# A change to a kernel

A Trainium2 kernel in raw Bass. Each change is traced through the code before it is run; then its result is given, and at the end why.

## The inputs

From the reference program:

~~~python
D_MODEL = 1024
BATCH = 1
SEQ = 256
DEPTH = 1
D_RNN = D_MODEL
RNN_BLOCKS = 16
RNN_BLOCK_W = D_RNN // RNN_BLOCKS
CONV_W = 4
LRU_C = 8.0
HEAD_DIM = 64
N_Q_HEADS = D_MODEL // HEAD_DIM
N_KV_HEADS = 4
GQA_GROUP = N_Q_HEADS // N_KV_HEADS
WINDOW = 128
ATTN_BLOCK = WINDOW
ROPE_THETA = 10000.0
Q_W = N_Q_HEADS * HEAD_DIM
KV_W = N_KV_HEADS * HEAD_DIM
D_FF = 4 * D_MODEL
PLE_DIM = 256
NORM_EPS = 1e-6
IN_WIDTHS = [D_RNN, D_RNN, Q_W, KV_W, KV_W, D_MODEL, D_MODEL]
IN_TOTAL = int(sum(IN_WIDTHS))
SPLIT_IDX = [int(v) for v in np.cumsum(IN_WIDTHS)[:-1]]
CHUNK = 64
Q_BLOCK = 128
MLA_HEADS = 8
Q_LORA = 384
KV_LORA = 256
NOPE_DIM = 64
ROPE_DIM = 32
V_DIM = 64
POOL_WIDTH = 512
POOL_WINDOWS = (2, 4, 8, 16)
N_POOL_GROUPS = len(POOL_WINDOWS)
POOL_GROUP_DIM = POOL_WIDTH // N_POOL_GROUPS
MEM_LEN = 256
MEM_HEADS = 4
MEM_HEAD_DIM = D_MODEL // MEM_HEADS
N_GROUPS = 4
EXPERTS_PER_GROUP = 8
N_EXPERTS = N_GROUPS * EXPERTS_PER_GROUP
EXPERT_FF = 256
TOP_K = 2
def setup_inputs(seed=0):
    out = dict(first_inputs(seed))
    for name, value in second_inputs(seed + 1).items():
        if name != "x":
            out[name + "_2"] = value
    return out
def setup_inputs(seed=0):
    import zlib
    import numpy as np
    out = dict(_drawn_inputs(seed))
    spreads = {}
    factors = {'g_mix': 4.034,
     'conv_b': 2.882,
     'b_rg': 8.0,
     'b_ig': 8.0,
     'q_gain': 5.504,
     'k_gain': 8.0,
     'sinks': 4.079,
     'g_ple': 8.0,
     'mix_norm_g_2': 6.359,
     'q_norm_g_2': 8.0,
     'kv_norm_g_2': 8.0,
     'xattn_norm_g_2': 8.0,
     'mem_norm_g_2': 8.0,
     'ffn_norm_g_2': 2.837,
     'b_router_group_2': 34.766,
     'b_router_expert_2': 12.628,
     'final_norm_g_2': 7.957}
    for name, (base, spread) in spreads.items():
        noise = np.random.default_rng([zlib.crc32(name.encode()), seed]).standard_normal(out[name].shape)
        drawn = base * np.exp(spread * noise) if base else spread * noise
        out[name] = __import__('jax').numpy.asarray(drawn.astype(out[name].dtype))
    for name, factor in factors.items():
        out[name] = (out[name] * factor).astype(out[name].dtype)
    return out
~~~

## The kernel

This version passes the check below. Parts that the changes do not touch are left out, as marked.

~~~python
from contextlib import ExitStack
import numpy as np
import concourse.bass as bass
from concourse import mybir
ALU = mybir.AluOpType
ACT = mybir.ActivationFunctionType
AXX = mybir.AxisListType.X
F = mybir.dt.float32
R = mybir.dt.float32r
I32 = mybir.dt.int32
S = 256
D = 1024
NRAW = 4
# ... lines 14 to 25 left out
CONSTS = [("ident", 128), ("mask1", 384), ("mask2", 384), ("rope", 128), ("inv", 16), ("order", 36),
# ... lines 27 to 33 left out
def constants():
    at, n = offsets(CONSTS)
    c = np.zeros((128, n), np.float32)
    c[:, at["ident"]:at["ident"] + 128] = np.eye(128, dtype=np.float32)
# ... lines 38 to 67 left out
def plan_units():
# ... lines 69 to 79 left out
    mat("w_xkv_2", (0,), 1024, [(512 * b, 512) for b in range(4)])
# ... lines 81 to 104 left out
            for r in range(4):
                u.append((("moe_in", p, r), [(("w_exp_gate_2", "w_exp_up_2")[r // 2], 2 * p, r % 2, 2, 0, 1024, 0)]))
        else:
            for k in range(2):
                u.append((("moe_out", p, k), [("w_exp_down_2", 2 * p, k, 2, 0, 1024, 0)]))
    return u
GROUPS = ([("x", 0), ("x", 1), ("qkv", 0), ("qkv", 1), ("qkv", 2), ("g", 0), ("g", 1)] + [("gates", b) for b in range(4)] +
          [("w_rnn_proj", 0), ("w_rnn_proj", 1)] + [("w_xkv_2", b) for b in range(4)] +
          [("w_attn_proj", 0), ("w_attn_proj", 1), ("w_out", 0), ("w_out", 1)] + [("w_up", b) for b in range(8)] +
          [("p", 0), ("w_ple_proj", 0), ("w_ple_proj", 1), ("w_ple_gate", 0), ("w_ple_gate", 1)] + [("lat", b) for b in range(3)] +
          [("w_q_up_2", 0), ("w_q_up_2", 1), ("w_kv_up_2", 0), ("w_kv_up_2", 1)] + [("gates2", b) for b in range(4)] +
          [ ("w_pool_branch_2", 0), ("w_pool_branch_2", 1), ("w_attn_branch_2", 0), ("w_attn_branch_2", 1),
           ("w_mix_out_2", 0), ("w_mix_out_2", 1), ("w_xq_2", 0), ("w_xq_2", 1), ("w_xo_2", 0), ("w_xo_2", 1), ("router", 0)])
TURNS = [("x", 8), ("mem", 8), ("m", 8), ("mlp", 8), ("p", 2), ("ple", 8), ("mix2", 8), ("q", 3), ("k", 2), ("m2", 8), ("xa", 8),
         ("ffn", 8)]
# ... lines 120 to 126 stand in the diff
     "cols_mm", "cols", "lam", "lam_exp", "xr0", "mem_rs", "xc0", "xc", "gate_mm", "gate_a", "rnn_u", "rnn_m", "rnn_root",
     "gelu_sq", "gelu_q", "gelu_t", "gelu", "scan", "rnn_y", "y_hi", "y_lo", "tables", "qk_sq", "qk_sum", "rq", "k_scaled",
     "rope_d", "rope", "mem_scaled", "kq_mm", "kq_T", "sc_mm", "sc_add", "negmax", "expd", "sk", "sk_exp",
     "prob", "pt_mm", "pt", "val_mm", "o_hi", "o_lo", "merged", "const_r", "hid_sq", "hid_hi", "hid_lo", "down_half",
     "mlp_x", "ple_x", "zt", "pooled", "pool_mm", "pool_hi", "pool_lo", "cs_arg", "cs", "krope2", "qrope2", "kc",
     "t2_mm", "t2", "xs_mm", "xmax", "xexp", "xprob", "xt_mm", "xt", "xv_mm", "xo_hi", "xo_lo", "xs_scaled", "logits",
     "route_e", "mask_d", "xo_first", "rank_mm", "root", "sums", "flag", "rank", "weights", "xn_hi", "xn_lo",
     "sel", "cs_w", "ch_mm", "ch", "g_mm", "g_x", "rise_t", "rise_g", "ht_mm", "ht", "half_mm", "yy_hi", "yy_lo", "spread",
     "xt_sum", "h_weighted", "out_x", "out_a", "out_y"])
SEQ = S
def starts(rows):
    return offsets(rows)[0]
def build(nc, A, out):
    with ExitStack() as ctx:
        S = {k: ctx.enter_context(nc.semaphore(f"s_{k}")) for k in SEMAPHORES}
        PE, ACTE, DVE, POOL, SP = nc.tensor, nc.scalar, nc.vector, nc.gpsimd, nc.sync
        def sb(name, n, dt=F):
            return ctx.enter_context(nc.sbuf_tensor(name, [128, n], dt))
        RAW = [sb(f"raw{i}", SLOT) for i in range(NRAW)]
        X = sb("X", 2048)
        S0 = sb("S0", 2048)
        S1 = sb("S1", 2048)
        KW = sb("KW", 512)
        PC = sb("PC", 137)
        ROW = sb("ROW", 256)
        CAT, CN = offsets(CONSTS)
        CT = sb("CT", CN)
        NR = sb("NR", 128)
        SM = sb("SM", 768)
        early = ExitStack()
        def sbe(name, n, dt=F, stack=early):
            return stack.enter_context(nc.sbuf_tensor(name, [128, n], dt))
        GA = sb("GA", 2048)
        GB = sb("GB", 2048)
        BT = sb("BT", 2304)
        RA = sb("RA", 2080)
        RB = sb("RB", 2048)
        RC = sb("RC", 2048)
        RDK = sb("RDK", 2048)
        RD, KT = RDK[:, 0:1024], RDK[:, 1024:2048]
        TH, TL = [sbe("th0", 2048, R), 0], [sbe("tl0", 2048, R), 0]
        WH = [sbe(f"wh{i}", SLOT, R) for i in range(NW)]
        WL = [sbe(f"wl{i}", SLOT, R) for i in range(NW)]
        TH[1], TL[1] = sbe("th1", 2048, R), sbe("tl1", 2048, R)
# ... lines 171 to 173 left out
        PB = [ctx.enter_context(nc.psum_tensor(f"pb{i}", [128, 512], F)) for i in range(8)]
        def v3(t, a, n, off=0):
            return t[:, off:off + a * n].rearrange("p (a n) -> p a n", a=a)
# ... lines 177 to 179 left out
        ident = cst("ident", 128)
        PCOL = {**starts(ROWS1), **{k: v + 120 for k, v in starts(ROWS2).items()}, "g_mix": 129}
        def col(name, c):
            o = PCOL[name] + c
            return PC[:, o:o + 1]
        small_at = [0]
        def small(n):
            o = small_at[0]
            small_at[0] += n
            assert small_at[0] <= 768, small_at
            return SM[:, o:o + n]
        units = plan_units()
        U = {key: i for i, (key, _) in enumerate(units)}
        NU = len(units)
        NUD = U["moe_in", 0, 0]
# ... lines 195 to 201 stand in the diff
            return i % NRAW if i < NUD else (MFIRST + MSLOTS)[i - NUD] if i < NUD + NF else MSLOTS[(i - NUD - NF) % NM]
        def landing(i):
            return S[f"raw_{ {'y0': 'th', 'y1': 'tl'}.get(slot(i), slot(i)) }"]
        landed, total = [], {}
        for i, (_, parts) in enumerate(units):
            at = landing(i).name
            total[at] = total.get(at, 0) + 16 * len(parts)
            landed.append(total[at])
        def shape_of(i):
            _, parts = units[i]
            return parts[0][3], sum(p[5] for p in parts)
        GN = {key: n for n, key in enumerate(GROUPS)}
        def banks_of(key):
            return (6, 7) if GN[key] % 2 else (4, 5)
        def evicted(key, n=2):
# ... lines 217 to 226 left out
        rb = small(36)
# ... lines 228 to 245 left out
        rs_of = {name: small(2) for name in ("mlp", "ple", "mix2", "xa", "ffn")}
        rs_of["qk"] = small(4)
        rs_of["q"], rs_of["k"] = rs_of["qk"][:, 0:2], rs_of["qk"][:, 2:4]
        s2_of = {name: small(2) for name in ("mlp", "ple", "mix2", "xa", "ffn")}
# ... lines 250 to 254 left out
        Xv = v3(X, 2, 1024)
# ... lines 256 to 304 left out
        def raw_of(i):
            kc, w = shape_of(i)
            return RAW[i % NRAW][:, 0:kc * w]
# ... lines 308 to 313 left out
        def load(i):
            _, parts = units[i]
            kc, w = shape_of(i)
            flat = FLAT[slot(i)]
            dst = v3(flat, kc, w)
            m = i - NUD
            if m >= NF + NM:
                SP.wait_ge(S["used"], i - NM + 1)
            elif m >= 0 and slot(i) == "rd":
                SP.wait_ge(S["used"], U["gates2", 3, 1] + 1)
            elif m >= 0 and slot(i) in ("ga", "gb", "bt"):
                SP.wait_ge(S["turn_mm"], TB_["m2"] + 8)
            elif m >= 0 and slot(i) in ("th", "tl"):
                SP.wait_ge(S["used"], U["w_xq_2", 1, 1] + 1)
            elif m >= 0 and slot(i) in ("ra", "rc"):
                SP.wait_ge(S["xs_mm"], 4)
            elif m >= 0 and slot(i) == "rb":
# ... lines 331 to 337 stand in the diff
                    SP.wait_ge(landing(first), landed[first])
            elif m >= 0:
                SP.wait_ge(S["lo"], NUD - NRAW + late_slots.index(slot(i)))
            elif i >= NRAW:
                if i == NRAW:
                    SP.wait_ge(S["used"], 1)
                else:
                    SP.wait_ge(S["lo"], i - NRAW)
            for (name, lead, r0, n, c0, cw, at) in parts:
                if name == "w_exp_down_2":
                    src = A[name][0, lead:lead + 2, 128 * r0:128 * r0 + 128, :].rearrange("e p n -> p e n")
                    d = v3(flat, 2, 1024)
                elif name.startswith("w_exp"):
                    src = A[name][0, lead:lead + 2].rearrange("e (p r k) n -> p r e (k n)", r=2, k=4)[:, r0]
                    d = v3(flat, 2, 1024)
                elif name.startswith("w_router"):
                    src = A[name][0].rearrange("(k p) n -> p k n", p=128)
                    d = dst[:, :, at:at + cw]
                elif name == "w_in":
# ... lines 357 to 368 left out
        def sp_main():
# ... lines 370 to 378 left out
            load(2)
            load(3)
            load(4)
            for j, name in enumerate(("w_rg", "w_ig")):
                w = A[name][0].rearrange("(c h) i j -> h i c j", h=2)
                for h in range(2):
                    SP.wait_ge(S["blocks_0"], 1)
                    SP.dma_start(BLOCKS[64 * h:64 * h + 64, j, :, 64 * h:64 * h + 64], w[h]).then_inc(S["d_bd"], 16)
            load(5)
            SP.dma_start(CT[:, 128:CN], A["const"][:, 128:CN]).then_inc(S["d_const"], 16)
            for dst, src in ((gq, A["q_gain"][0]), (gk, A["k_gain"][0]), (snk, A["sinks"][0]),
                             (rb[:, 0:4], A["b_router_group_2"][0]), (rb[:, 4:36], A["b_router_expert_2"][0])):
                SP.dma_start(dst, src.partition_broadcast(128)).then_inc(S["d_bcast"], 16)
            for i in range(6, NUD):
                load(i)
# ... lines 394 to 400 stand in the diff
                load(i)
        def pe_weights(i):
            if i == 1:
                PE.wait_ge(S["lo_half"], 1)
            else:
                PE.wait_ge(S["lo"], i)
            kc, w = shape_of(i)
            return v3(WH[i % NW], kc, w), v3(WL[i % NW], kc, w), kc
        def pe_raw(i):
            PE.wait_ge(landing(i), landed[i])
            return FLAT[slot(i)]
        def pe_mm3(o, lh, ll, rh, rl, start, stop):
            PE.matmul(o, lh, rh, start=start, stop=False, skip_group_check=True)
            PE.matmul(o, lh, rl, start=False, stop=False, skip_group_check=True)
            return PE.matmul(o, ll, rh, start=False, stop=stop, skip_group_check=True)
# ... lines 416 to 471 left out
        def ffn_turned(c):
            if c in (4, 6):
                return S["turn_lo"], TB_["ffn"] + c // 2 - 1
            return S["turn_hi"], TB_["ffn"] + (c + 1 if c < 4 else c // 2 + 3)
        def pe_turn(name, src, chunks, banks=(0, 1, 2, 3), step=1, ready=None, free=None):
            for c in chunks:
# ... lines 478 to 482 left out
                elif free is not None:
                    for f in free(b):
                        PE.wait_ge(*f)
                for t in range(2):
                    x = src[:, t, 128 * c:128 * c + 128] if step == 1 else src[:, t, c:128 * step:step]
                    m = PE.transpose(PB[b][:, 128 * t:128 * t + 128], x, ident)
                m.then_inc(S["turn_mm"], 1)
        def pe_row(rs, b):
            for t in range(2):
                m = PE.matmul(PB[b][:, 128 * t:128 * t + 128], rs[:, t:t + 1].to_broadcast([128, 128]), ident, start=True, stop=True,
# ... lines 493 to 504 left out
        def pe_turn_k():
            PE.wait_ge(S["rope"], 8)
            for j in range(2):
                for c in range(2):
                    for t in range(2):
                        h = 2 * j + c
                        m = PE.transpose(PB[2 + j][:, c * 256 + t * 128:c * 256 + t * 128 + 128], KD[:, t, 128 * h:128 * h + 128], ident)
                m.then_inc(S["kq_mm"], 1)
        def pe_turn_q(j):
            b = 2 + j % 2
            PE.wait_ge(S["kq_T"], j + 1)
            for c in range(2):
                for t in range(2):
                    m = PE.transpose(PB[b][:, c * 256 + t * 128:c * 256 + t * 128 + 128],
                                     QK[:, t, (2 * j + c) * 128:(2 * j + c) * 128 + 128], ident)
            m.then_inc(S["kq_mm"], 1)
        def pe_scores(n):
            if n == 0:
                PE.wait_ge(S["kq_T"], 6)
            else:
                PE.wait_ge(S["sc_add"], 4 * n)
# ... lines 526 to 538 left out
        def pe_scores2(n, two):
            for i in (2 * two, 2 * two + 1):
                h, b = heads_of(n)[i], i % 2
                if i >= 2:
                    PE.wait_ge(S["sc_add"], 4 * n + i - 1)
                elif n == 5:
                    PE.wait_ge(S["sc_add"], 4 * (n - 1) + 3 + i)
# ... lines 546 to 548 left out
        def pe_turn_probs(n, two, scored=0):
            SS = SSV[n].rearrange("p (h n) -> p h n", h=4)
            if two == 0:
                PE.wait_ge(S["prob"], 2 * n + 2)
            if scored:
                PE.wait_ge(S["sc_add"], scored)
            for i in (2 * two, 2 * two + 1):
                b = i % 2
                if i == 0 and n not in (0, 4):
                    PE.wait_ge(S["pt"], 4 * n - 1)
                if i >= 2:
                    PE.wait_ge(S["pt"], 4 * n + i - 1)
                for j in range(3):
                    m = PE.transpose(PB[b][:, 128 * j:128 * j + 128], SS[:, i, 128 * j:128 * j + 128], ident)
                m.then_inc(S["pt_mm"], 1)
        def pe_values(n):
            heads = list(zip(heads_of(n), AREA[n], (0, 0, 256, 256)))
# ... lines 566 to 571 stand in the diff
                                 start=start, stop=stop, skip_group_check=True)
            for h, PT, c0 in heads:
                part(h, PT, c0, 0, 0, c0 == 0, True)
            for h, PT, c0 in heads:
                part(h, PT, c0, 0, 1, False, False)
            for h, PT, c0 in heads:
                part(h, PT, c0, 1, 1, False, True).then_inc(S["val_mm"], 1)
        def pe_down(b):
            for r in range(2):
                i = U["w_down", b, r]
                hi, lo, _ = pe_weights(i)
                if r == 0:
                    PE.wait_ge(S["hid_lo"], 2 * b + 2)
                if b == 0 and r == 0:
                    PE.wait_ge(S["turn_lo"], TB_["mlp"] + 8)
# ... lines 587 to 603 left out
        def pe_turn2(q, src):
# ... lines 605 to 611 left out
            for h in range(8):
# ... lines 613 to 615 left out
                for t in range(2):
                    m = PE.transpose(PB[bank][0:96, 256 * (h % 2) + 128 * t:256 * (h % 2) + 128 * t + 128], src(t, h), ident)
                if h % 2:
                    m.then_inc(S["t2_mm"], 1)
        def pe_m_scores(h):
# ... lines 621 to 624 left out
            elif h == 0:
# ... lines 626 to 632 left out
        def pe_m_turn(h):
# ... lines 634 to 637 left out
            for mt in range(2):
                for t in range(2):
                    m = PE.transpose(PB[2][:, 256 * mt + 128 * t:256 * mt + 128 * t + 128],
                                     E[:, 256 * t + 128 * mt:256 * t + 128 * mt + 128], ident)
# ... lines 642 to 653 left out
        def pe_main():
# ... lines 655 to 661 left out
            for c in range(8):
                if c >= 4:
                    PE.wait_ge(*copied(c - 4))
                for t in range(2):
                    m = PE.transpose(PB[c % 4][:, 128 * t:128 * t + 128], v3(X, 2, D)[:, t, c:1024:8], ident)
# ... lines 667 to 671 left out
            for b in range(2):
# ... lines 673 to 677 left out
                if b == 0:
                    PE.wait_ge(S["d_rows"], 224)
                    PE.wait_ge(S["turn_lo"], TB_["x"] + 8)
                    PE.transpose(PB[0][:, 0:112], S0[0:112, 0:128], ident[0:112, 0:112]).then_inc(S["cols_mm"], 1)
                    PE.wait_ge(S["cols_mm"], 1)
                    PE.transpose(PB[0][:, 128:137], S0[0:9, 128:256], ident[0:9, 0:9]).then_inc(S["cols_mm"], 1)
# ... lines 684 to 698 left out
            def turn_mem(*chunks):
                if chunks[0] == 0:
                    PE.wait_ge(S["mem_scaled"], 2)
                pe_turn("mem", v3(RB, 2, D), chunks, banks=(2, 3), free=lambda b: [(S["sc_add"], 4)])
# ... lines 703 to 721 left out
            for b in range(4):
                for r in range(2):
                    if b < 2:
                        pe_features(("w_xkv_2", b), r, 2, 0, turned("mem") if b == 0 else None, at_xkv[b, r])
                    else:
                        pe_tokens(("w_xkv_2", b), r, 2, 0, 0, 512, None, at_xkv[b, r])
# ... lines 728 to 774 left out
            def row_mix2():
                PE.wait_ge(*scaled("mix2"))
                PE.wait_ge(S["turn_lo"], TB_["mix2"] + 8)
                pe_row(rs_of["mix2"], 0)
# ... lines 779 to 825 left out
            at_xo = {(0, 0): {2: lambda: pe_m_scores(2), 3: lambda: pe_m_scores(3)},
                     (1, 0): {0: lambda: pe_m_turn(2), 2: lambda: pe_m_turn(3), 3: lambda: pe_m_values(2), 5: lambda: pe_m_values(3)},
                     (0, 1): {},
                     (1, 1): {3: lambda: turn_x("ffn", "w_xo_2", range(4), free=lambda b: [(S["xo_lo"], 4), (S["xexp"], 8)])}}
# ... lines 830 to 836 left out
            def router(chunks):
                for k in chunks:
                    PE.wait_ge(*ffn_turned(k))
                    m = PE.matmul(PB[b0][64 * (k % 2):64 * (k % 2) + 36, 0:256], v3(RAW[ROUTER % NRAW], 8, 36)[:, k, :], chunk(S1, k),
# ... lines 841 to 846 left out
            for t in range(2):
                PE.wait_ge(*evicted(("w_xo_2", 1), t + 1))
                for c in range(4, 8):
                    if t == 0:
                        PE.wait_ge(*ffn_turned(c - 4))
                    m = PE.transpose(PB[c % 4][:, 128 * t:128 * t + 128], v3(X, 2, D)[:, t, 128 * c:128 * c + 128], ident)
# ... lines 853 to 862 left out
            def pe_warm(n):
                for _ in range(n):
                    PE.matmul(PB[0][:, 0:256], ident, cst("upper", 256), start=True, stop=True, skip_group_check=True)
# ... lines 866 to 885 left out
        def act_turn(name, chunks, gain, which, scale=1.0, c0=0, banks=(0, 1, 2, 3), free=None):
# ... lines 887 to 943 left out
        def act_gelu_square(j):
# ... lines 945 to 948 left out
            elif j == 1:
# ... lines 950 to 1012 left out
        def act_main():
# ... lines 1014 to 1127 left out
            def act_xkv(b):
                act_done(("w_xkv_2", b), 1)
                if b < 2:
                    act_copy_pair(("w_xkv_2", b), lambda h: RA[:, (4 * b + 2 * h) * 256:(4 * b + 2 * h) * 256 + 512])
                else:
                    act_copy_pair(("w_xkv_2", b), lambda t: MV[:, t, 512 * (b - 2):512 * (b - 2) + 512])
            act_unit("w_xkv_2", 0, 0)
            act_probs(0, 0)
            act_unit("w_xkv_2", 0, 1)
            act_probs(0, 1)
            act_exps(1, 0)
            for n in (1, 2, 3):
                act_xkv(n - 1)
                act_values(n - 1, (S["used"], U["w_rnn_proj", 1, 1] + 1) if n == 1 else None)
                act_unit("w_xkv_2", n, 0)
# ... lines 1143 to 1145 left out
                act_unit("w_xkv_2", n, 1)
# ... lines 1147 to 1150 left out
            for b in range(2):
                for r in range(2):
# ... lines 1153 to 1155 left out
                    if (b, r) == (1, 0):
                        ACTE.wait_ge(S["merged"], 2)
                        act_turn("m", range(4), None, 0, scale=0.5, free=[(S["used"], U["w_xkv_2", 3, 1] + 1)])
# ... lines 1159 to 1254 left out
            for b in range(2):
                act_done(("w_q_up_2", b), 0)
                ACTE.wait_ge(*scaled("qk"))
                for t in range(2):
                    ACTE.activation(QM[:, t, 384 * b:384 * b + 384], PB[banks_of(("w_q_up_2", b))[t]][:, 0:384], ACT.Copy,
                                    scale=rs_of["q"][:, t:t + 1]).then_inc(evicted(("w_q_up_2", b))[0], 1)
            for b in range(2):
# ... lines 1262 to 1264 left out
                for t in range(2):
                    ACTE.activation(KC[:, t, 4 * b:4 * b + 4, 0:64], i[t][:, :, 0:64], ACT.Copy,
                                    scale=rs_of["k"][:, t:t + 1]).then_inc(S["kc"], 1)
                for t in range(2):
                    ACTE.activation(VM[:, t, 4 * b:4 * b + 4, :], i[t][:, :, 64:128], ACT.Copy,
                                    scale=rs_of["k"][:, t:t + 1]).then_inc(evicted(("w_kv_up_2", b))[0], 1)
# ... lines 1271 to 1342 left out
            def act_ffn(chunks):
                for c in chunks:
                    ACTE.wait_ge(S["turn_mm"], TB_["ffn"] + c + 1)
# ... lines 1346 to 1353 left out
            act_seed(s2_of["ffn"], D)
# ... lines 1355 to 1359 left out
            ACTE.wait_ge(*scaled("ffn"))
            for t in range(2):
                ACTE.activation(XN4[0][:, t], by_chunks[:, t], ACT.Copy, scale=rs_of["ffn"][:, t:t + 1]).then_inc(S["xn_hi"], 1)
# ... lines 1363 to 1366 left out
        def pool_main():
# ... lines 1368 to 1375 left out
            POOL.memset(SEL0[:, :].bitcast(F).rearrange("p (a n) -> p a n", n=64)[:, :, CAP:64], 0.0).then_inc(S["zero"], 1)
# ... lines 1377 to 1382 left out
        def dve_lo(i):
# ... lines 1384 to 1386 left out
            DVE.tensor_tensor(lo_of(i), raw_of(i), hi_of(i).bitcast(F), ALU.subtract).then_inc(S["lo"], 1)
        def dve_unit(*key):
            dve_lo(U[key] + NW - 1)
# ... lines 1390 to 1447 left out
        def dve_turn(name, chunks, gain, which, scale=1.0, c0=0, banks=(0, 1, 2, 3)):
            for c in chunks:
                DVE.wait_ge(S["turn_hi"], TB_[name] + c + 1)
                DVE.scalar_tensor_tensor(chunk(TL[which], c0 + c), PB[banks[c % len(banks)]][:, 0:256], col(gain, c) if gain else scale,
                                         chunk(TH[which], c0 + c).bitcast(F), ALU.mult, ALU.subtract).then_inc(S["turn_lo"], 1)
# ... lines 1453 to 1492 left out
        def dve_rnn_lo(j):
            DVE.wait_ge(S["y_hi"], j + 1)
            DVE.tensor_tensor(chunk(TL[1], 2 * j, 2), chunk(RB, 2 * j, 2), chunk(TH[1], 2 * j, 2).bitcast(F),
# ... lines 1496 to 1522 left out
        def dve_masked(n):
# ... lines 1524 to 1526 left out
            for b, (i, w, o) in enumerate(((0, 256, 128), (1, 256, 128), (0, 128, 0), (1, 128, 0))):
                DVE.wait_ge(S["sc_mm"], 4 * n + b + 1)
                DVE.tensor_tensor(SS[:, i::2, o:o + w], v3(PB[b], 2, w), cst("mask1", w, o).unsqueeze(1).to_broadcast([128, 2, w]),
                                  ALU.add).then_inc(S["sc_add"], 1)
        def dve_masked2(n, two):
# ... lines 1532 to 1534 left out
            for i in (2 * two, 2 * two + 1):
                DVE.wait_ge(S["sc_mm"], 4 * n + i + 1)
                DVE.tensor_tensor(SS[:, i], PB[i % 2][:, 0:384], cst("mask2", 384), ALU.add).then_inc(S["sc_add"], 1)
        def dve_max(n):
            SS, w = SSV[n].rearrange("p (h n) -> p h n", h=4), W[n % 2]
            mx, nm, h0 = w["mx"], w["nm"], heads_of(n)[0]
            DVE.wait_ge(S["sc_add"], 4 * n + 4)
# ... lines 1542 to 1573 left out
        def dve_values(n):
            c = DST[n] + heads_of(n)[0] // 2
            DVE.wait_ge(S["o_hi"], 2 * n + 2)
            DVE.tensor_tensor(chunk(TL[1], c, 2), PB[3][:, :], chunk(TH[1], c, 2).bitcast(F), ALU.subtract).then_inc(S["o_lo"], 2)
# ... lines 1578 to 1657 left out
        def dve_rope2_k():
# ... lines 1659 to 1667 left out
            for t in range(2):
                DVE.tensor_scalar(KC[:, t, :, 64:96], k_[:, t].unsqueeze(1).to_broadcast([128, 8, 32]), rs_of["mix2"][:, t:t + 1], None,
# ... lines 1670 to 1686 left out
        def dve_m_values(h):
            DVE.wait_ge(S["xo_hi"], h + 1)
            DVE.tensor_tensor(TL[1][:, 512 * h:512 * h + 512], PB[3][:, :], TH[1][:, 512 * h:512 * h + 512].bitcast(F),
                              ALU.subtract).then_inc(S["xo_lo"], 1)
        SQ_OF = {"x": "x", "mlp": "w_out", "ple": "mlp", "mix2": "ple", "q": "q", "k": "k", "xa": "w_mix_out_2", "ffn": "w_xo_2"}
# ... lines 1692 to 1716 left out
        def dve_route():
            L3 = v3(L, 2, 36)
            DVE.wait_ge(S["logits"], 2)
            DVE.wait_ge(*scaled("ffn"))
            b1 = banks_of(("router", 0))[1]
            for t in range(2):
                DVE.scalar_tensor_tensor(L3[:, t], PB[b1][:, 36 * t:36 * t + 36], rs_of["ffn"][:, t:t + 1], rb, ALU.mult,
# ... lines 1724 to 1771 left out
            def low(t, r):
                DVE.wait_ge(S["xn_hi"], t + 1)
                hi, lo = [x[:, t, 2 * r:2 * r + 2] for x in XN4]
                DVE.scalar_tensor_tensor(lo, by_chunks[:, t, 2 * r:2 * r + 2], rs_of["ffn"][:, t:t + 1], hi.bitcast(F), ALU.mult,
# ... lines 1776 to 1779 left out
            DVE.scalar_tensor_tensor(rank, PB[1][:, 0:64], 1.0, MK[:, :].bitcast(F), ALU.add, ALU.mult).then_inc(S["rank"], 1)
# ... lines 1781 to 1807 left out
        def dve_main():
# ... lines 1809 to 1812 left out
            for n, c in enumerate((4, 6, 0, 2)):
                DVE.wait_ge(S["turn_hi"], 2 * n + 2)
                DVE.tensor_tensor(chunk(TL[0], c, 2), chunk(S1, c, 2), chunk(TH[0], c, 2).bitcast(F), ALU.subtract).then_inc(S["turn_lo"], 2)
            for h in range(2):
                DVE.wait_ge(S[("hi_half", "hi")[h]], 1)
                a = slice(256 * h, 256 * h + 256)
                DVE.tensor_tensor(v3(WL[1], 4, 512)[:, :, a], v3(RAW[1], 4, 512)[:, :, a], v3(WH[1], 4, 512)[:, :, a].bitcast(F),
# ... lines 1820 to 1953 left out
            dve_rnn_lo(3)
            dve_unit("w_rnn_proj", 0, 0)
            dve_masked(0)
            dve_unit("w_rnn_proj", 0, 1)
            dve_max(0)
            dve_turn("mem", range(4), "mem_norm_g_2", 0, banks=(2, 3))
            dve_gated("w_rnn_proj", 1, 0, GA)
            dve_unit("w_rnn_proj", 1, 0)
            dve_turn("mem", range(4, 8), "mem_norm_g_2", 0, banks=(2, 3))
            dve_unit("w_rnn_proj", 1, 1)
            dve_masked(1)
            dve_probs(0)
            dve_max(1)
            dve_unit("w_xkv_2", 0, 0)
            dve_gated("w_rnn_proj", 1, 1, GA)
# ... lines 1969 to 1979 stand in the diff
                    if (b, r) == (0, 0):
                        dve_values(3)
                    dve_unit("w_attn_proj", b, r)
                    if (b, r) == (1, 0):
                        dve_turn("m", range(4), None, 0, scale=0.5)
                dve_gated("w_attn_proj", 1, b, GB, into=GA)
            for b in range(2):
                for r in range(2):
                    dve_unit("w_out", b, r)
                    if (b, r) == (0, 0):
                        dve_turn("m", range(4, 8), None, 0, scale=0.5)
                    if (b, r) == (1, 0):
                        dve_turn("mlp", range(4), "g_mlp", 0)
                dve_resid("w_out", b)
            for b in range(9):
                if b < 8:
# ... lines 1996 to 1999 left out
                    if b == 1:
                        dve_scale("mlp", ssq["w_out"], D, rs_of["mlp"],
                                  lambda: DVE.tensor_tensor(mlp_rs2, rs_of["mlp"], rs_of["mlp"], ALU.mult))
                    for h in range(2):
# ... lines 2004 to 2008 left out
                        DVE.tensor_tensor(chunk(TL[1], c0, 2), s, chunk(TH[1], c0, 2).bitcast(F), ALU.subtract).then_inc(S["hid_lo"], 1)
# ... lines 2010 to 2026 left out
            dve_scale("ple", ssq["mlp"], D, rs_of["ple"], lambda: DVE.tensor_scalar(ple_hrs, rs_of["ple"], 0.5, None, ALU.mult))
            for b in range(2):
# ... lines 2029 to 2033 left out
                for t in range(2):
                    g, ee, xx = [x[:, t, 512 * b:512 * b + 512] for x in (GT, EB, Xv)]
# ... lines 2036 to 2043 left out
            dve_scale("mix2", ssq["ple"], D, rs_of["mix2"], lambda: DVE.tensor_scalar(mix_hrs, rs_of["mix2"], 0.5, None, ALU.mult))
# ... lines 2045 to 2056 left out
            dve_then(DVE.tensor_tensor(rs2, rs_of["mix2"], rs_of["mix2"], ALU.mult))
# ... lines 2058 to 2061 left out
            dve_rsqrt(rs_of["qk"], [(ssq["q"], 384), (ssq["k"], 256)])
            dve_after()
            DVE.tensor_tensor(v3(rs_of["qk"], 2, 2), v3(rs_of["qk"], 2, 2), rs_of["mix2"].unsqueeze(1).to_broadcast([128, 2, 2]),
# ... lines 2065 to 2083 left out
            for g in range(4):
                DVE.wait_ge(S["pool_hi"], g // 2 * 2 + 2)
                DVE.scalar_tensor_tensor(chunk(TL[1], g), PB[2 + g // 2][:, 256 * (g % 2):256 * (g % 2) + 256], col("pool_scale_2", g),
                                         chunk(TH[1], g).bitcast(F), ALU.mult, ALU.subtract).then_inc(S["pool_lo"], 1)
# ... lines 2088 to 2114 left out
            def xa_factors():
                dve_then(DVE.tensor_scalar(xa_rs, rs_of["xa"], 0.0625, None, ALU.mult))
                return DVE.tensor_scalar(xa_nrs, rs_of["xa"], -0.0625, None, ALU.mult)
# ... lines 2118 to 2120 left out
            dve_scale("xa", ssq["w_mix_out_2"], D, rs_of["xa"], xa_factors)
# ... lines 2122 to 2138 left out
            dve_resid("w_xo_2", 0)
            dve_unit("w_xo_2", 1, 1)
            dve_resid("w_xo_2", 1, "xo_first")
            for c in (4, 6):
                DVE.wait_ge(S["turn_mm"], TB_["ffn"] + c + 1)
                DVE.tensor_scalar(chunk(S1, c), PB[c % 4][:, 0:256], col("ffn_norm_g_2", c), None, ALU.mult).then_inc(S["turn_lo"], 1)
            DVE.wait_ge(S["square"], SQ["w_xo_2"] + 4)
            s4 = ssq["w_xo_2"].rearrange("p (t b) -> p t b", t=2)
            DVE.tensor_tensor(s2_of["ffn"], s4[:, :, 0], s4[:, :, 1], ALU.add).then_inc(S["sums"], 1)
            DVE.wait_ge(S["sums"], 1)
            dve_rsqrt_seeded(rs_of["ffn"], s2_of["ffn"], D, 2)
            dve_route()
        NP = NE // 2
        LAST67 = max(n for n in range(len(GROUPS)) if n % 2)
        LAST45 = max(n for n in range(len(GROUPS)) if n % 2 == 0)
# ... lines 2154 to 2165 stand in the diff
            sp_branch()
            def gather_after(p):
                return p // PS + 1 if p % PS == PS - 1 and p + 1 < NP else 0
            def gather_bank(q, k):
                return PB[(6, 7, 2, 3, 0, 1, 6, 7)[k] if q == 0 else (6, 7, 4 + (PS * q - 1) % 2)[k % 3]]
            def rise_bank(p):
                return PB[4 + p % 2]
            def choose_bank(p):
                return PB[(3, 0, 1, 2)[p]] if p < 4 else rise_bank(p)
            def down_bank(p, h):
                return PB[(4 if p == NP - 1 else 6) + h]
            def selected(q, t=1):
                return S["sel"], 2 * q + t + 1
            def pe_choose(p):
                q, b = p // PS, choose_bank(p)
# ... lines 2181 to 2196 left out
            def pe_gather(q, k, parts=(0, 1)):
# ... lines 2198 to 2200 left out
                elif q > 0 and k == 0:
# ... lines 2202 to 2206 left out
                elif q > 0 and k == 2:
                    PE.wait_ge(S["ht"], PS * q)
                elif q > 0:
# ... lines 2210 to 2240 left out
            def pe_turn_hidden(p):
                PE.wait_ge(S["rise_g"], p + 1)
                for f in range(2):
                    m = PE.transpose(rise_bank(p)[:, 128 * f:128 * f + 128], HS[p % 2][:, 128 * f:128 * f + 128], ident)
                m.then_inc(S["ht_mm"], 1)
            def pe_down(p):
                for k in range(2):
                    w = pe_raw(U["moe_out", p, k]).rearrange("p (e n) -> p e n", e=2)
                    if k == 0:
# ... lines 2250 to 2253 left out
                        elif 0 < p < NP - 1:
                            PE.wait_ge(S["yy_lo"], 2 * p)
                    for h in range(2):
                        for j in range(2):
                            m = PE.matmul(down_bank(p, h)[64 * j:64 * j + 64, :], HT[p % 2][:, 128 * k + 64 * j:128 * k + 64 * j + 64],
# ... lines 2259 to 2261 left out
                        elif k == 1:
                            m.then_inc(S["half_mm"], 1)
            def pe_spread(p):
# ... lines 2265 to 2270 left out
                for t in range(2):
                    for h in range(2):
                        for i in range(2):
                            m = PE.matmul(PB[2 * t + h][:, :], SET[p % 4][:, 128 * t:128 * t + 128], YY[p % 2][i][:, 512 * h:512 * h + 512],
                                          start=(p == 0 and i == 0), stop=False, skip_group_check=True)
                m.then_inc(S["spread"], 1)
            def pe_last_spread():
                p = NP - 1
                for h in range(2):
                    PE.wait_ge(S["yy_lo"], 2 * p + h + 1)
                    for t in range(2):
                        for i in range(2):
                            m = PE.matmul(PB[2 * t + h][:, :], SET[p % 4][:, 128 * t:128 * t + 128], YY[p % 2][i][:, 512 * h:512 * h + 512],
# ... lines 2284 to 2333 left out
            def act_choose(p):
# ... lines 2335 to 2338 left out
                ACTE.activation(v3(SET[p % 4], 2, 128), b[:, 0:384].rearrange("p (t n) -> p t n", t=2)[:, :, 0:128],
# ... lines 2340 to 2346 left out
            def act_sparse():
                for i in range(2):
                    ACTE.activation(IW[:, 320 * i:320 * i + 128], ident, ACT.Copy).then_inc(S["const_r"], 1)
                ACTE.activation(IW[:, 192:256], ident[:, 0:64], ACT.Copy, scale=0.0).then_inc(S["const_r"], 1)
# ... lines 2351 to 2354 left out
                def tanh(p):
# ... lines 2356 to 2358 left out
                    ACTE.activation(HS[p % 2], rise_bank(p)[:, 0:256], ACT.Tanh, scale=0.5).then_inc(S["rise_t"], 1)
# ... lines 2360 to 2368 left out
                def hidden(p):
# ... lines 2370 to 2372 left out
                    ACTE.activation(HT[p % 2], rise_bank(p)[:, 0:256], ACT.Copy).then_inc(S["ht"], 1)
# ... lines 2374 to 2406 left out
            def dve_split_weights():
# ... lines 2408 to 2411 left out
                DVE.tensor_tensor(w[:, :, 1], v3(cw, 2, 32), w[:, :, 0].bitcast(F), ALU.subtract).then_inc(S["weights"], 1)
# ... lines 2413 to 2418 left out
            def dve_sparse():
                dve_split_weights()
                dve_slot_weights(0)
                def gated(p):
                    s, b = HS[p % 2], rise_bank(p)
# ... lines 2424 to 2428 left out
                def results_lo(p):
                    for h in range(2):
                        hi, lo = [x[:, 512 * h:512 * h + 512] for x in YY[p % 2]]
                        DVE.wait_ge(S["yy_hi"], 2 * p + h + 1)
                        DVE.tensor_tensor(lo, down_bank(p, h)[:, :], hi.bitcast(F), ALU.subtract).then_inc(S["yy_lo"], 1)
# ... lines 2434 to 2494 left out
            for h in range(2):
                ACTE.activation(half(S1, 0, h), half(S1, 0, h), ACT.Copy, scale=fr[:, 0:1]).then_inc(S["out_a"], 1)
            def store(eng, sem, t, h):
                eng.dma_start(out[0, 128 * t:128 * t + 128, 512 * h:512 * h + 512], half(S1, t, h)).then_inc(S[sem], 16)
            SP.wait_ge(S["out_a"], 5)
            store(SP, "d_out", 0, 0)
            SP.wait_ge(S["out_y"], 3)
            store(SP, "d_out", 1, 0)
            SP.wait_ge(S["out_y"], 4)
            store(SP, "d_out", 1, 1)
            ACTE.wait_ge(S["out_a"], 6)
            store(ACTE, "d_out", 0, 1)
            SP.wait_ge(S["d_out"], 64)
        def dense(late):
            CB = [sbe(f"CB{i}", 2048, F, late)[:, :] for i in range(4)]
# ... lines 2510 to 2516 stand in the diff
            def pe_dense():
                PE.wait_ge(S["xs_scaled"], 2)
                PE.wait_ge(S["evict0"], K_LAST[0])
                PE.wait_ge(S["evict1"], K_LAST[1])
# ... lines 2521 to 2527 stand in the diff
                for t in range(2):
                    m = PE.transpose(PB[0][0:32, 128 * t:128 * t + 128], cw[:, 32 * t:32 * t + 32], ident)
                m.then_inc(S["ch_mm"], 1)
                PE.wait_ge(S["ch"], 1)
                PE.wait_ge(S["rank"], 1)
                for it in range(NP):
                    if it >= 4:
                        PE.wait_ge(S["sel" if it % 2 == 0 else "g_x"], (it - 4) // 2 + (3 if it % 2 == 0 else 1))
                    for j in range(2):
                        m = PE.matmul(PB[it % 4][:, 256 * j:256 * j + 256], ident[0:32, 2 * it + j:2 * it + j + 1].to_broadcast([32, 128]),
                                      cwT, start=True, stop=True, skip_group_check=True)
                    m.then_inc(S["g_mm"], 1)
                PE.wait_ge(S["xt_sum"], 8)
                for kind, p in EXPERT_ORDER:
                    if kind == "in":
                        for r in range(4):
# ... lines 2544 to 2546 left out
                            for j in range(2):
# ... lines 2548 to 2557 left out
                                elif r == 3:
                                    m.then_inc(S["half_mm"], 1)
                    else:
                        for k in range(2):
                            w = pe_raw(U["moe_out", p, k]).rearrange("p (e n) -> p e n", e=2)
                            PE.wait_ge(S["ht"], 2 * p + 2)
                            if p == 0 and k == 0:
                                PE.wait_ge(S["sel"], 2 + NP // 2)
                                PE.wait_ge(S["g_x"], NP // 2)
                            for bank in range(4):
                                t, h = bank // 2, bank % 2
                                for j in range(2):
                                    kk = 2 * ((2 * p + j) % 4) + k
                                    c = slice(kk * 256 + t * 128, kk * 256 + t * 128 + 128)
                                    m = PE.matmul(PB[bank][:, :], HH[:, c], w[:, j, 512 * h:512 * h + 512],
                                                  start=(p == 0 and j == 0 and k == 0), stop=(p == NP - 1 and j == 1 and k == 1),
                                                  skip_group_check=True)
# ... lines 2575 to 2581 stand in the diff
                for it in range(1, NP, 2):
                    ACTE.wait_ge(S["g_mm"], it + 1)
                    ACTE.activation(cb_of(it), PB[it % 4][:, :], ACT.Copy).then_inc(S["g_x"], 1)
                for e_ in range(NE):
                    p, j, s = e_ // 2, e_ % 2, GS[:, 512 * (e_ % 2):512 * (e_ % 2) + 512]
                    if j == 0:
                        ACTE.wait_ge(S["half_mm"], p + 1)
                    else:
                        ACTE.wait_ge(S["used"], U["moe_in", p, 3] + 1)
                    if e_ >= 2:
                        ACTE.wait_ge(S["ht"], e_ - 1)
                    ACTE.activation(s, PB[4 + 2 * j][:, :], ACT.Tanh, scale=0.5).then_inc(S["rise_t"], 1)
                    if e_ == 1:
                        ACTE.dma_start(FG[:, :], A["final_norm_g_2"].partition_broadcast(128)).then_inc(S["d_fing"], 16)
                    ACTE.wait_ge(S["h_weighted"], e_ + 1)
                    if e_ >= 4:
                        ACTE.wait_ge(S["used"], U["moe_out", p - 2, 1] + 1)
                    ACTE.activation(chunk(HH, 2 * (e_ % 4), 2), s, ACT.Copy).then_inc(S["ht"], 1)
                ACTE.activation(unused, eps, ACT.Sqrt).then_inc(S["root"], 1)
            def pool_dense():
                for e_ in range(NE):
# ... lines 2603 to 2607 left out
                    cb = CB[e_ // 8][:, 256 * (e_ % 8):256 * (e_ % 8) + 256].unsqueeze(1).to_broadcast([128, 2, 256])
# ... lines 2609 to 2620 left out
                    DVE.tensor_copy(cb_of(it), PB[it % 4][:, :]).then_inc(S["sel"], 1)
                for e_ in range(NE):
                    j, s = e_ % 2, GS[:, 512 * (e_ % 2):512 * (e_ % 2) + 512]
                    b = 4 + 2 * j
                    DVE.wait_ge(S["rise_t"], e_ + 1)
                    dve_then(DVE.scalar_tensor_tensor(s, s, 1.0, PB[b][:, :], ALU.add, ALU.mult))
                    dve_after()
                    DVE.tensor_tensor(s, s, PB[b + 1][:, :], ALU.mult).then_inc(S["rise_g"], 1)
            pe_dense()
            act_dense()
            pool_dense()
            dve_dense()
            finish(FG, [(S["used"], NU)] * 4)
        early.close()
        with ExitStack() as first:
# ... lines 2636 to 2644 stand in the diff
        SEL0, MK, UO = [sbe(n, w, R, normed) for n, w in (("SEL0", 1024), ("MK", 64), ("UO", 256))]
        XN4 = [x[:, :].rearrange("p (t k q) -> p t k q", t=2, k=8) for x in XN]
        by_chunks = X[:, :].rearrange("p (t q k) -> p t k q", t=2, k=8)
        sp_main()
        pe_main()
        act_main()
        pool_main()
        dve_main()
        for eng in (PE, ACTE, DVE, POOL, SP):
            eng.wait_ge(S["flag"], 1)
        largest = nc.values_load(flag[0:1, 0:1], min_val=0, max_val=2 * SEQ)
        at = steps[0]
        with nc.If(largest < CAP + 1):
            with ExitStack() as late:
                sparse(late)
        steps[0] = at
        normed.close()
        with nc.Else():
            with ExitStack() as late:
                sp_branch()
                dense(late)
def kernel(**inputs):
# ... lines 2667 to 2674 left out
    out = nc.dram_tensor("out_0", (1, S, D), F, kind="ExternalOutput").ap()
    build(nc, aps, out)
    r = _run(nc, [arrays], core_ids=[0])
    return r.results[0]["out_0"]
~~~

## The check

Each version is built for the chip and then run in the instruction-level simulator with its race detector on. The run must end, and the outputs must be finite and agree with the reference within bounds. A version can fail by a data race, a semaphore race, a deadlock, NaN or inf, wrong values, a read of memory that it has not written, or a refusal by the build. The simulator fills memory that was never written with NaN and refuses most reads of bytes that still belong to an earlier tile.

## Change 1, to the kernel above

~~~diff
--- before.py
+++ after.py
@@ -120,7 +120,7 @@
 SQUARES = [("x", 2), ("mem", 2), ("w_out", 4), ("mlp", 4), ("ple", 4), ("q", 2), ("k", 2), ("w_mix_out_2", 4), ("w_xo_2", 4)]
 SCALES = ["x", "mlp", "ple", "mix2", "qk", "xa", "ffn"]
 SEMAPHORES = (
-    [f"raw_{i}" for i in (*range(NRAW), "rd", "ga", "gb", "bt", "th", "tl", "ra", "rc", "rb", "s0", "s1")] +
+    [f"raw_{i}" for i in (*range(NRAW), "rd", "ga", "gb", "bt", "th", "tl", "sf", "ra", "rc", "rb", "s0", "s1")] +
     ["d_x", "d_rows", "d_first", "d_const", "d_bd", "d_bcast", "d_mem", "d_pos", "d_gffn", "d_poolw", "d_p", "d_fing",
      "d_out",
      "d_half", "hi_half", "lo_half", "xt_a", "xt_d", "zero", "blocks_0", "hi", "lo", "used", "evict0", "evict1", "turn_mm", "turn_hi", "turn_lo", "square", "rs", "row_mm", "row", "step_d", "step_a",
@@ -195,7 +195,7 @@
         late_slots = [i % NRAW for i in range(NUD - NRAW, NUD)]
         FLAT = {n: RAW[n][:, :] for n in range(NRAW)}
         FLAT.update({"rd": RDK[:, :], "ga": GA[:, :], "gb": GB[:, :], "bt": BT[:, 0:2048], "ra": RA[:, 0:2048], "rc": RC[:, :], "rb": RB[:, :], "s0": S0[:, :], "s1": S1[:, :]})
-        MFIRST = ["th", "tl"]
+        MFIRST = ["th", "tl", "sf"]
         MSLOTS = ["rd", "ga", "gb", "bt", late_slots[0], "ra", "rc", late_slots[1], "rb", late_slots[2], "s0", late_slots[3], "s1", "y0", "y1"]
         NF, NM = len(MFIRST), len(MSLOTS)
         def slot(i):
@@ -331,7 +331,7 @@
                 SP.wait_ge(S["xv_mm"], 4)
             elif m >= 0 and slot(i) == "s0":
                 SP.wait_ge(S["square"], SQ["w_xo_2"] + 4)
-            elif m >= 0 and slot(i) in ("s1", late_slots[3], "y0", "y1"):
+            elif m >= 0 and slot(i) in ("sf", "s1", late_slots[3], "y0", "y1"):
                 SP.wait_ge(S["used"], ROUTER + 1)
                 if slot(i) in ("y0", "y1"):
                     first = NUD + ("y0", "y1").index(slot(i))
@@ -394,7 +394,7 @@
                 if i == U["w_xo_2", 0, 0]:
                     for m in range(NF, NF + 4):
                         load(NUD + m)
-            for m in (NF + 4, *range(NF), *range(NF + 5, NF + NM)):
+            for m in (NF + 4, 0, 1, *range(NF + 5, NF + 11), 2, *range(NF + 11, NF + NM)):
                 load(NUD + m)
         def sp_branch():
             for i in range(NUD + NF + NM, NU):
@@ -566,6 +566,8 @@
             PE.wait_ge(S["pt"], 4 * n + 4)
             if n not in (0, 4):
                 PE.wait_ge(S["o_lo"], 2 * n)
+            if n < 3:
+                PE.wait_ge(S["sc_add"], 4 * (n + 1) + 4)
             def part(h, PT, c0, key, tokens, start, stop):
                 rows, c = slice(64 * (h % 2), 64 * (h % 2) + 64), c0 + 128 * tokens
                 return PE.matmul(PB[3][rows, c:c + 128], att_val(n, h, key), PT[:, 128 * (key + tokens):128 * (key + tokens) + 128],
@@ -1969,11 +1971,11 @@
             dve_unit("w_xkv_2", 0, 1)
             for n in (1, 2, 3):
                 dve_values(n - 1)
+                dve_unit("w_xkv_2", n, 0)
                 dve_probs(n)
                 if n < 3:
                     dve_masked(n + 1)
                     dve_max(n + 1)
-                dve_unit("w_xkv_2", n, 0)
                 dve_unit("w_xkv_2", n, 1)
             for b in range(2):
                 for r in range(2):
@@ -2154,12 +2156,9 @@
         K_LAST = {0: evicted(GROUPS[LAST45])[1], 1: evicted(GROUPS[LAST67])[1]}
         def sparse(late):
             sbe("gap", 64, F, late)
-            SET = [sbe(f"SET{i}", 256, R, late) for i in range(4)]
             FG = sbe("FG", 1024, F, late)
             CS = sbe("CS", 4, F, late)
             IW = sbe("IW", 448, R, late)
-            HS = [sbe(f"HS{i}", 256, F, late)[:, :] for i in range(2)]
-            HT = [sbe(f"HT{i}", 256, F, late)[:, :] for i in range(2)]
             XG = sbe("XG", 8 * SET_W + 64 - CAP, F, late)
             PS = SET_E // 2
             SP.dma_start(FG[:, :], A["final_norm_g_2"].partition_broadcast(128)).then_inc(S["d_fing"], 16)
@@ -2510,7 +2509,7 @@
             FG, GS = FGD, GSD
             CW = sbe("CWd", 256, F, late)
             XT = sbe("XTd", 2048, F, late)[:, :]
-            HH = sbe("HHd", 2048, F, late)[:, :]
+            HH, XS = HHD[:, :], CB[3]
             cwT = CW[0:32, :]
             def cb_of(it):
                 return CB[it // 4][:, 512 * (it % 4):512 * (it % 4) + 512]
@@ -2521,7 +2520,7 @@
                 for c in range(8):
                     for t in range(2):
                         m = PE.transpose(PB[4 + c // 2][:, 256 * (c % 2) + 128 * t:256 * (c % 2) + 128 * t + 128],
-                                         v3(HH, 2, 1024)[:, t, c::8], ident)
+                                         v3(XS, 2, 1024)[:, t, c::8], ident)
                     if c % 2:
                         m.then_inc(S["xt_mm"], 1)
                 PE.wait_ge(S["weights"], 1)
@@ -2575,7 +2574,7 @@
                             m.then_inc(S["used"], 1)
             def act_dense():
                 for t in range(2):
-                    ACTE.activation(v3(HH, 2, 1024)[:, t], Xv[:, t], ACT.Copy, scale=rs_of["ffn"][:, t:t + 1]).then_inc(S["xs_scaled"], 1)
+                    ACTE.activation(v3(XS, 2, 1024)[:, t], Xv[:, t], ACT.Copy, scale=rs_of["ffn"][:, t:t + 1]).then_inc(S["xs_scaled"], 1)
                 ACTE.wait_ge(S["ch_mm"], 1)
                 ACTE.activation(cwT, PB[0][0:32, 0:256], ACT.Copy).then_inc(S["ch"], 1)
                 ACTE.wait_ge(S["xt_mm"], 8)
@@ -2636,9 +2635,12 @@
             FLAT.update({n: sbe(f"m{n}", 2048, F, first)[:, :] for n in MFIRST})
         with ExitStack() as results:
             YY = [[sbe(f"YH{i}", 1024, R, results), sbe(f"YL{i}", 1024, R, results)] for i in range(2)]
+            SET = [sbe(f"SET{i}", 256, R, results) for i in range(4)]
+            HS = [sbe(f"HS{i}", 256, F, results)[:, :] for i in range(2)]
+            HT = [sbe(f"HT{i}", 256, F, results)[:, :] for i in range(2)]
         with ExitStack() as general:
-            FGD, GSD = sbe("FGd", 1024, F, general), sbe("GSd", 1024, F, general)
-        sb("place", 4096)
+            FGD, GSD, HHD = [sbe(n, w, F, general) for n, w in (("FGd", 1024), ("GSd", 1024), ("HHd", 2048))]
+        sb("place", 6144)
         FLAT.update({n: sb(f"m{n}", 2048)[:, :] for n in ("y0", "y1")})
         normed = ExitStack()
         XN = [sbe("XNH", 2048, R, normed), sbe("XNL", 2048, R, normed)]
~~~

### Trace

1. The hunks, in order.
   - `SEMAPHORES` gains `raw_sf`.
   - `MFIRST` becomes `["th","tl","sf"]`, so NF goes 2 to 3. NM stays 15.
   - In `load`, "sf" joins the branch that waits `used >= ROUTER+1`.
   - The tail order of `sp_main` becomes `(NF+4, 0, 1, NF+5..NF+10, 2, NF+11..NF+14)`.
   - `pe_values` gains a wait on `sc_add` for n<3.
   - In the DVE loop, `dve_unit("w_xkv_2", n, 0)` moves ahead of `dve_probs`, `dve_masked` and `dve_max`.
   - SET, HS and HT move from `late` to a `results` stack that overlays the first slots.
   - Dense: HH becomes HHD, allocated in `general`, and the scaled x goes to `XS = CB[3]`.
   - `place` grows from 4096 to 6144 columns.

2. Slot indices. With NF=3, m=0,1,2 are th, tl, sf, and m=3..17 are MSLOTS: 3 rd, 4 ga, 5 gb, 6 bt, 7 late0, 8 ra, 9 rc, 10 late1, 11 rb, 12 late2, 13 s0, 14 late3, 15 s1, 16 y0, 17 y1. The early loop `range(NF, NF+4)` loads 3..6. The tail loads 7, 0, 1, 8..13, 2, 14..17. Together that is 0..17, each once. `sp_branch` starts at `NUD+NF+NM`, so nothing is skipped or doubled.

3. Does the reuse wait still match? A unit with m >= NF+NM waits `used >= i-NM+1`, and its slot is `MSLOTS[(i-NUD-NF)%NM]`. For m=18 the index is 15%15=0, rd, last held by m=3, and `used >= NUD+4` means units up to NUD+3 are used. The formula is free of NF.

4. The y0 and y1 waits. `first = NUD + index` gives th (m=0) and tl (m=1), and SP waits `landed[first]` on `raw_th` and `raw_tl`. y0 and y1 share those semaphores with th and tl. Their `landed` values follow unit order: th 16, y0 32. The wait separates the two DMAs, and sf has its own `raw_sf`. `landing` maps only y0 and y1, so `S["raw_sf"]` resolves.

5. Where do the new first slots lie? `first` allocates mth, mtl and msf, 2048 each, 24576 bytes in all, over the bytes of `early` after `early.close()`. That region held TH[0], TL[0] and then WH[0], in declaration order (th0, tl0, wh0...), so sf covers columns 4096..6143, the start of WH[0] if SLOT is 2048 or more. Loading sf waits `used >= ROUTER+1`. Is every WH[0] reader done by then? The PE uses units in order and the router is the last unit before NUD. The last writers of WH/WL precede their PE uses. Router lows would be DVE work, yet the router matmul reads `RAW[ROUTER % NRAW]` directly.

6. Could anything newer occupy columns 4096..6143 after ROUTER? Now `place` is 6144 and those follow 2048 columns later. y0 and y1 come from `sb` at 6144..10239, and XN sits at 10240..14335. These formerly lay at 4096 and 8192. Do they fit over the freed early space? th0, tl0, WH, WL, th1 and tl1 form the early region. XN is written after ffn scaling, while TH[1] and TL[1] carried xo values read by the w_xo_2 matmuls. XN copies wait `scaled("ffn")`, which follows `square >= SQ["w_xo_2"]+4`, squares of the last residual, after all w_xo_2 uses. SEL0 is the exception: POOL memsets its upper columns behind lines 1368 to 1375, which are left out.

7. SEL0's new position. `normed` allocates XNH, XNL, then SEL0, MK, UO: columns 14336 onwards, where the old place was 12288. If SLOT is 2048 and NW is 2 or so, the early layout is th0, tl0, wh0, wh1, wl0, wl1, th1, tl1: th1 starts at 12288 and tl1 at 14336. So SEL0 moves from th1 to tl1, under that assumption. Does the POOL memset wait cover TL[1]? TL[1]'s last reader is the w_xo_2 matmul, as is TH[1]'s: `pe_mm3` reads lh then ll for each chunk. A wait naming the last w_xo_2 use closes both, while the deciding lines are left out. MK is written in routing, after ffn scaling.

8. Space. The persistent tensors total RAW 8192 (for SLOT 2048), X, S0, S1 6144, KW 512, PC 137, ROW 256, NR 128, SM 768, GA, GB 4096, BT 2304, RA 2080, RB, RC, RDK 6144, and CT about 1500. That is near 32,300 columns, about 129 KB. After `early`: place 6144, y 4096, and XN+SEL0+MK+UO 4096+1344: 15,680 columns, 62.7 KB. Sum near 192 KB against about 208 KiB. The late dense stack, with normed closed, is 10,240 + CB 8192 + CW 256 + XT 2048 = 20,736 columns, 83 KB, giving about 212 KB. This is within 5 KiB of the limit, and left-out widths prevent a byte total. Before the change dense was 8192 + 8192 + 256 + 2048 + HH 2048 = 20,736 columns. HHd's departure cancels the larger `place`, so dense has not grown. The sparse one: place +2048, minus SET 1024, HS 512, HT 512 = 0 growth. But sparse opens before `normed.close()`, and its total is likewise unchanged. The main-phase stack grows by 2048 columns but stays below sparse.

9. Overlays. `results`: YY 4096 + SET 1024 + HS 512 + HT 512 = 6144 columns, exactly `place`. SET, HS and HT lie over sf, columns 4096..6143. `general`: 1024+1024+2048 = 4096, so FGD, GSD and HHD lie over th and tl only.

10. Does sparse write SET, HS or HT before unit m=2 is consumed? m=2 is NUD+2: `moe_in 0, r=2`. SET[0] is written by `act_choose(0)`, whose source bank comes from `pe_choose(0)`, and its spread use comes after the experts of pair 0. HS[0] is written by tanh(0), after rise of r=0,1. r 0,1 are `w_exp_gate_2` and r 2,3 `w_exp_up_2`; bank 4 holds gate and up halves together, since tanh reads `[:, 0:256]` of `rise_bank(p)`. If `rise_t` waits for the gate only, HS[0] would be written while the PE reads sf for r=2. HS[0] is at 5120. The waits of `tanh` and `act_choose` are left out (2335 to 2346, 2356 to 2358). `act_dense` shows the pattern: tanh for j=0 waits `half_mm >= p+1`, an increment signalled at an early r.

11. That question for sparse: `rise_bank(0)` is PB[4], one bank for gate and up; ACT reading it while PE still writes up would be a PSUM collision per the Trainium skill's PSUM page, so tanh must wait for the whole of pair 0, r=3 included. Both gate and up 256 columns fill 512. That closes HS, and HT follows. SET[0] remains: `choose_bank(0)` = PB[3], `choose_bank(1..3)` = PB[0..2], banks separate from rise, so these chooses can run early. Formerly YY covered the same kind of region, but YY follows pe_down. An early `act_choose(0)` would write SET[0] at 4096..4351 over sf weights still unread. Its wait is unseen, though `gather_bank(0,k)` uses banks 2,3,0,1 for k=2..5, so a choose of pairs 0..3 into PB[0..3] has to follow the gather in its own bank; choose likely comes after gather, near the rise. Whether it follows r=2's use is in the left-out lines.

12. Dense HH on th/tl. HHD starts at 2048 columns, over tl (m=1). `chunk(HH,0,2)` is written after `rise_t` 1, which waits `half_mm >= 1`, and after `h_weighted`, which needs `rise_g`, which reads PB[5], up. So r=3 landed: m=0,1,2 used. GSD covers 1024..2047 in th, written after half_mm; unchanged. FGD's DMA is at e_==1. HHD's old content is used.

13. XS = CB[3]. ACT writes it, PE transposes read it (`xt_mm`), and cb_of(12..15) overwrites it. ACT's odd copies follow its own wait `xt_mm >= 8`. DVE's `cb_of(12)` waits g_mm>=13, issued by PE after its transposes; matmuls complete in order on PE, so g_mm implies the transposes have finished. `xt_mm>=8` needs semaphore semantics unchanged. NP=16, so CB[3] is its 12 to 15.

14. The attention reorder. `dve_values(n-1)`, then `dve_unit(xkv,n,0)` = dve_lo ahead, then probs, masked, max. `dve_lo` waits for `hi` of a unit NW-1 ahead, made by ACT's `act_unit("w_xkv_2",n,0)`, issued after `act_values(n-1)` and before probs. ACT at that point needs `val_mm` and act_xkv(n-1) evictions. Does PE's `pe_values(n-1)` now wait on something DVE does only later? `pe_values(n)` waits `sc_add >= 4(n+1)+4`. For n=0: 8, from `dve_masked(1)`, done before the loop. For n=1: 12, from `dve_masked(2)` in trip n=1, before `dve_values(1)` in trip 2. For n=2: 16, from `dve_masked(3)` in trip 2.

15. Can masked(2) in trip 1 proceed? It now sits behind dve_lo for unit xkv(1,0)+NW-1. That lo needs WL slot free, `used` for unit xkv(1,0)-1 = xkv(0,1), and ACT hi. PE must finish xkv(0,1) first, with pe_values(0) waiting only for sc_add 8 and pt 4. masked(2) needs scores 2, whose issue may be inside xkv(1,0). lo for pe_weights of xkv(1,0) was made earlier. `dve_probs(1)` feeds pt. ACT probs sit after act_unit(n,0), matching the moved DVE order. No cycle appears; the new pe wait for 12 would close one if pe_values(1) came before the scores 2 matmuls. Since `pe_scores(2)` must precede masked(2), which preceded max(2), and values 1 follow later, this is consistent.

16. Weighing. The indices, the overlays' sizes, the semaphores and the wait order all close. The riskiest new access is `act_choose(0)` writing SET[0] over sf, whose wait is unprinted; the gather banks put it after the gather in its own bank, and the spare lines do not show more. The forecast leans to a pass, with a data race there as the main alternative.

Verdict before the run: it passes the check (chance of passing: 66 in 100).

### Result

The version passed the check. It also gave the right result on a Trainium2 chip.

## Why change 1 passed

A near version failed with a data race:

~~~text
PsumBankConflict: PSUM bank conflict (core 0): PE WRITE(pb3) and the earlier DVE READ(pb3) both use PSUM bank 3, partitions 0-31, and nothing orders them: the earlier instruction is DVE instruction #244 and engine PE is only synchronized with DVE instructions through #242.
Prior Instruction I-6467 : DVE TensorTensor wait:S[s_sc_mm]>=12 out=[dt.float32@S0_set+384:[[2048, 128], [768, 2], [1, 128]]] in=[dt.float32@pb3_set:[[512, 128], [1, 256]], dt.float32@CT_set+128:[[1496, 128], [0, 2], [1, 128]]] op=AluOpType.add  update:S[s_sc_add]++1
[cut]
~~~

From that version to this one:

~~~diff
--- before.py
+++ after.py
@@ -567,4 +567,6 @@
             if n not in (0, 4):
                 PE.wait_ge(S["o_lo"], 2 * n)
+            if n < 3:
+                PE.wait_ge(S["sc_add"], 4 * (n + 1) + 4)
             def part(h, PT, c0, key, tokens, start, stop):
                 rows, c = slice(64 * (h % 2), 64 * (h % 2) + 64), c0 + 128 * tokens
~~~

The easiest place to break is PSUM bank 3. `pe_values(n)` writes `PB[3][rows, c:c + 128]`, while `dve_masked(n + 1)` reads `PB[3]` at b=3. The two are different engines on one bank. The Trainium skill's "PSUM" page says such overlap is a collision unless ordered.

The present code calls `dve_unit("w_xkv_2", n, 0)` before `dve_masked(n + 1)`. A PE wait on that unit's `lo` therefore says nothing about the mask reads. Placed after the masks, it likely gave that ordering.

The line that keeps it right is `PE.wait_ge(S["sc_add"], 4 * (n + 1) + 4)` under `if n < 3`. `dve_masked(n + 1)` increments `sc_add` once per bank, so the fourth increment marks its `PB[3]` read as complete. The values are 8, 12 and 16 for n=0, 1, 2. For n=3 no later group of masks exists in this run of reads.

The near version differs only by that guarded wait. Its message names a DVE TensorTensor waiting `s_sc_mm>=12`, which is 4·2+3+1, the b=3 read of `dve_masked(2)`. PE knew DVE only through #242 while the read was #244. The PE write is likely in `pe_values(1)`; the message cuts off before naming it. The rule comes from the message and that page.

The trace in hindsight. The forecast was right, but not by the deciding reason. Step 14 computed 8, 12, 16 correctly and tested the wait only for deadlock. It did not ask what the wait protects: the `PB[3]` read in `dve_masked(n + 1)` against the `PB[3]` write in `pe_values(n)`.

Step 10 is false: "an increment signalled at an early r"; the printed code has `elif r == 3:` before `m.then_inc(S["half_mm"], 1)`.

Steps 7, 10, 11, 14 and 15 rested on left-out lines or guesses: SLOT and NW, the `tanh` and `act_choose` waits, and where scores are issued. The pass settles those doubts for the checked run: no deadlock, no space refusal, and no reported race on the SET and HS overlays. The chip run gave the right result.

To carry over. When a DVE step whose semaphore a PE wait relies on is moved ahead of reads of a PSUM bank, check whether that wait was also what ordered the next PE write to the bank, and whether a direct wait on the reader's last increment now does.
